# A change to a kernel

A Trainium2 kernel in raw Bass. Each change is traced through the code before it is run; then its result is given, and at the end why.

## The inputs

From the reference program:

~~~python
D_MODEL = 1024
BATCH = 1
SEQ = 256
DEPTH = 1
DA_HEADS = 4
DA_HEAD_DIM = 64
DA_WIDTH = DA_HEADS * 2 * DA_HEAD_DIM
SB_HEADS = 8
SB_HEAD_DIM = 64
SB_WIDTH = SB_HEADS * SB_HEAD_DIM
ROPE_THETA = 10000.0
Q_BLOCK = 128
IN_SIZES = (DA_WIDTH, DA_WIDTH, DA_WIDTH, SB_WIDTH, SB_WIDTH, SB_WIDTH, D_MODEL, D_MODEL)
IN_WIDTH = 3 * DA_WIDTH + 3 * SB_WIDTH + 2 * D_MODEL
N_EXPERTS = 32
TOP_K = 4
D_FF = D_MODEL
SWIGLU_LIMIT = 7.0
SWIGLU_ALPHA = 1.702
MOE_BLOCK = 256
NORM_EPS = 1e-5
kernel_name = "hybrid_diffattn_stickbreak_moe"
_drawn_inputs = setup_inputs
def setup_inputs(seed: int = 0) -> dict:
    key = jax.random.key(seed)
    ks = jax.random.split(key, 24)
    f32 = jnp.float32
    L, D, E, F = DEPTH, D_MODEL, N_EXPERTS, D_FF
    def nrm(k, shape, scale):
        return jax.random.normal(k, shape, f32) * scale
    return {
        "x": nrm(ks[0], (BATCH, SEQ, D), 1.0),
        "norm_mix_g": 1.0 + nrm(ks[1], (L, D), 0.01),
        "w_in": nrm(ks[2], (L, D, IN_WIDTH), D ** -0.5),
        "lambda_q1": nrm(ks[3], (L, DA_HEAD_DIM), 0.1),
        "lambda_k1": nrm(ks[4], (L, DA_HEAD_DIM), 0.1),
        "lambda_q2": nrm(ks[5], (L, DA_HEAD_DIM), 0.1),
        "lambda_k2": nrm(ks[6], (L, DA_HEAD_DIM), 0.1),
        "da_subln_g": 1.0 + nrm(ks[7], (L, 2 * DA_HEAD_DIM), 0.01),
        "w_da_out": nrm(ks[8], (L, DA_WIDTH, D), DA_WIDTH ** -0.5),
        "w_sb_out": nrm(ks[9], (L, SB_WIDTH, D), SB_WIDTH ** -0.5),
        "w_o": nrm(ks[10], (L, D, D), D ** -0.5),
        "norm_ffn_g": 1.0 + nrm(ks[11], (L, D), 0.01),
        "w_router": nrm(ks[12], (L, D, E), D ** -0.5),
        "b_router": nrm(ks[13], (L, E), 0.01),
        "w_gate": nrm(ks[14], (L, E, D, F), D ** -0.5),
        "b_gate": nrm(ks[15], (L, E, F), 0.01),
        "w_up": nrm(ks[16], (L, E, D, F), D ** -0.5),
        "b_up": nrm(ks[17], (L, E, F), 0.01),
        "w_down": nrm(ks[18], (L, E, F, D), F ** -0.5),
        "b_down": nrm(ks[19], (L, E, D), 0.01),
        "norm_final_g": 1.0 + nrm(ks[20], (D,), 0.01),
    }
def setup_inputs(seed=0):
    import zlib
    import numpy as np
    out = dict(_drawn_inputs(seed))
    spreads = {}
    factors = {'lambda_q2': 25.781,
     'da_subln_g': 3.667,
     'b_gate': 21.592,
     'b_up': 31.649,
     'b_down': 51.857,
     'norm_final_g': 200.0,
     'norm_ffn_g': 3.603,
     'b_router': 2.703}
    for name, (base, spread) in spreads.items():
        noise = np.random.default_rng([zlib.crc32(name.encode()), seed]).standard_normal(out[name].shape)
        drawn = base * np.exp(spread * noise) if base else spread * noise
        out[name] = __import__('jax').numpy.asarray(drawn.astype(out[name].dtype))
    for name, factor in factors.items():
        out[name] = (out[name] * factor).astype(out[name].dtype)
    return out
~~~

## The kernel

This version passes the check below. Parts that the changes do not touch are left out, as marked.

~~~python
from contextlib import ExitStack
import numpy as np
import concourse.bass as bass
import concourse.mybir as mybir
from concourse.alu_op_type import AluOpType as ALU
F32 = mybir.dt.float32
BF16 = mybir.dt.bfloat16
I32 = mybir.dt.int32
ACT = mybir.ActivationFunctionType
AX = mybir.AxisListType
P = 128
T = 256
NT = T // P
D = 1024
KC = D // P
# ... lines 16 to 18 left out
W512 = 512
E = 32
FF = 1024
TOP_K = 4
SLOTS = T // 4
ROUNDS = T // SLOTS
PAIRS = E // 2
PAIRS_PER_ITER = 2
ITERS = PAIRS // PAIRS_PER_ITER
SLOTS_AT_ALL = 12
SLOT_COLS = 4096
HEAD_LOADS = 14
LOADS_PER_PAIR = 12
LOADS_PER_ITER = PAIRS_PER_ITER * LOADS_PER_PAIR
# ... lines 33 to 36 left out
FIRST_COLS = T + W512
NEXT = E + 2
BQ = FF // (P // E)
NORM_EPS = 1e-5
# ... lines 41 to 57 left out
    for at in (1, T + 2):
# ... lines 59 to 69 left out
class Steps:
    def __init__(self, engine, semaphore, base=0):
        self.engine, self.semaphore, self.base, self.n = engine, semaphore, base, 0
    def step(self, instruction):
        instruction.then_inc(self.semaphore, 1)
        self.n += 1
    def settle(self):
        self.engine.wait_ge(self.semaphore, self.base + self.n)
QB, KB, VB, QA, KA, VA, GA0, GA1, GB0, GB1 = range(10)
STEP_OF_SLOT = [QB, KB, VB, QA, KA, VA, GA0, GA1, GB0, GB1]
HEAD_SLOT = {1: 1, 2: 2, 3: 3, 4: 4, 5: 5, 6: 6, 7: 7, 8: 1, 9: 2, 10: 3, 11: 5, 12: 4, 13: 6}
# ... lines 81 to 84 left out
    return 2 if n in HEAD_BEFORE else 1
def seven_banks(k):
# ... lines 87 to 93 stand in the diff
UNITS = LOADS_PER_PAIR // 2
START_FILL = 8
ASIDE_LOAD, ASIDE_FROM = 3, 3 * D
# ... lines 97 to 102 stand in the diff
def build(nc, x_d, first_d, lam_q1, lam_k1, lam_q2, lam_k2, subln_g, norm_ffn_g, w_router, b_router, b_gate, b_up,
          b_down4, norm_final_g, head_d, experts_d, const_d, out_d):
    ctx = ExitStack()
    with ctx:
        def sb(name, cols, dt=F32):
            return ctx.enter_context(nc.sbuf_tensor(name, [P, cols], dt))
        def sem(name):
            return ctx.enter_context(nc.semaphore(name))
        ring = sb("ring", SLOTS_AT_ALL * SLOT_COLS)
        def whole(s):
            at = SLOT_OF.index(s)
            return ring[:, at * SLOT_COLS:(at + 1) * SLOT_COLS]
# ... lines 115 to 119 left out
        xT_r = sb("xT", D)
# ... lines 121 to 147 left out
        x3 = x_t[:, :].rearrange("p (a n) -> p a n", a=NT)
        assert SLOT_OF.index(4) == SLOT_OF.index(10) + 1
        first = ring[:, SLOT_OF.index(10) * SLOT_COLS:SLOT_OF.index(10) * SLOT_COLS + KC + KC * FIRST_COLS]
# ... lines 151 to 175 left out
        xT = xT_r[:, :].rearrange("p (c s) -> p c s", c=KC)
        kbT = r_kv[:, 0:1024].rearrange("p (c t) -> p c t", c=4)
        vb3 = r_kv[:, 1024:2048].rearrange("p (a n) -> p a n", a=NT)
        out_w = [slot(HEAD_SLOT[12 + half], KC, W512) for half in range(2)]
        (w11, w12), (w21, w22) = [[out_w[half][:, 4 * k:4 * k + 4, :] for half in range(2)] for k in range(2)]
        w_sum2 = [r[:, :].rearrange("p (c n) -> p c n", c=2) for r in (g_r, xT_r)]
        (m11, m12), (m21, m22) = [[mixT[:, 4 * k:4 * k + 4, a * P:(a + 1) * P] for k in range(2)] for a in range(NT)]
# ... lines 183 to 188 stand in the diff
        bpart = [r[:, lo:lo + BQ].bitcast(BF16).rearrange("p (w n) -> p w n", w=2)
                 for r, lo in ((r_tb, 0), (r_wt, 0), (r_wt, BQ))]
# ... lines 191 to 226 left out
        ssq, table_junk, std, rstd = (small[:, 2 * k:2 * k + 2] for k in range(4))
# ... lines 228 to 235 left out
        nrd = small[:, 104:108]
        eps = small[:, 108:109]
# ... lines 238 to 244 stand in the diff
        sel_r, gs_r, gT_r = sb("sel", NT * P), sb("gs", NT * P), sb("g_T", NT * P)
        s_sel = sel_r[:, :].rearrange("p (a s) -> p a s", a=NT)
# ... lines 247 to 254 left out
        aside_w = aside.rearrange("p (k n) -> p k n", k=2)
# ... lines 256 to 264 left out
        ps = ctx.enter_context(nc.psum_tensor("ps", [P, 8 * W512], F32))
        def bank(b, n=1):
            return ps[:, b * W512:(b + n) * W512]
# ... lines 268 to 271 left out
        Y_B = 4
        slot_loaded = [sem(f"slot_loaded{s}") for s in range(SLOTS_AT_ALL)]
        unit_loaded = [sem(f"unit_loaded{m}") for m in range(UNITS)]
# ... lines 275 to 281 stand in the diff
        w_sums, m_sums, out_read = sem("w_sums"), sem("m_sums"), sem("out_read")
# ... lines 283 to 286 left out
        ld_bd4, ld_gfin, ld_bias, ld_bias3 = sem("ld_bd4"), sem("ld_gfin"), sem("ld_bias"), sem("ld_bias3")
        stored = sem("stored")
# ... lines 289 to 291 left out
        rstd_ready = sem("rstd_ready")
# ... lines 293 to 314 left out
        bias_parts, nr_ready, ssq1_ready, ssq2_ready = (sem(n) for n in (
# ... lines 316 to 328 stand in the diff
            engine.wait_ge(nr_ready, 1)
            rounds = engine.value_load(nr_i[0:1, 0:1], min_val=1, max_val=ROUNDS)
            with engine.If(rounds > 1):
# ... lines 332 to 343 left out
        def _(sp_):
            def load_first():
                for c in range(KC):
                    lo = KC + c * FIRST_COLS if c else 0
                    hi = KC + (c + 1) * FIRST_COLS
                    sp_.dma_start(first[:, lo:hi], first_d[:, lo:hi]).then_inc(ld_first[c], 16)
            def small_loads():
                sp_.dma_start(cst2, const_d[:, C_SEED:C_KEEP]).then_inc(ld_const, 16)
                sp_.dma_start(rope_t, const_d[:, C_ROPE:C_ROPE + 2 * T]).then_inc(ld_const, 16)
                sp_.dma_start(iota, const_d[:, C_IOTA:C_IOTA + SLOTS]).then_inc(ld_const, 16)
# ... lines 354 to 369 left out
            for n in HEAD_ORDER:
# ... lines 371 to 381 left out
                sp_.dma_start(whole(HEAD_SLOT[n]), head_v[n - 1]).then_inc(slot_loaded[HEAD_SLOT[n]], 16)
            def load_half(row, p, first_pair=False):
                m, odd = divmod(p, 2)
                cols = slice(odd * SLOT_COLS, (odd + 1) * SLOT_COLS)
                sp_.dma_start(whole(SLOT_OF[p]), experts_v[row][:, cols]
                              ).then_inc(unit_loaded[m] if odd and not first_pair else slot_loaded[SLOT_OF[p]], 16)
            def load_columns(row, p, lo, hi, loaded):
                at = (p % 2) * SLOT_COLS
                sp_.dma_start(whole(SLOT_OF[p])[:, lo:hi], experts_v[row][:, at + lo:at + hi]).then_inc(loaded, 16)
            def load_unit(row, m):
                sp_.dma_start(unit(m), experts_v[bass.ds(row, 1)].rearrange("k p n -> (k p) n")
                              ).then_inc(unit_loaded[m], 16)
# ... lines 394 to 397 left out
            def load_by_halves(row, p):
                load_columns(row, p, 0, SLOT_COLS // 2, closing_rows[p])
                load_columns(row, p, SLOT_COLS // 2, SLOT_COLS,
                             unit_loaded[p // 2] if p % 2 else slot_loaded[SLOT_OF[p]])
            def load_iteration(i, it, opening=False, closing=False):
                for q in range(PAIRS_PER_ITER):
                    if i is None and q == 0:
                        continue
# ... lines 406 to 417 stand in the diff
                        if n == PAIRS_PER_ITER and m == 0:
                            for p, loaded in enumerate((third_even, unit_loaded[0])):
                                sp_.wait_ge(load_used, n * LOADS_PER_PAIR + p + 1)
                                load_columns(row, p, 0, SLOT_COLS, loaded)
# ... lines 422 to 433 stand in the diff
                                             unit_loaded[m])
                                continue
# ... lines 436 to 441 stand in the diff
                                load_last(row)
                            else:
                                load_half(row, p)
# ... lines 445 to 448 left out
            for p in range(lower):
                sp_.wait_ge(*slot_free[SLOT_OF[p]])
# ... lines 451 to 457 left out
            sp_.wait_ge(*slot_free[HEAD_SLOT[13]])
# ... lines 459 to 463 left out
            sp_.wait_ge(*slot_free[SLOT_OF[LOADS_PER_PAIR - 1]])
# ... lines 465 to 471 left out
            load_iteration(1, 1, opening=True)
            with sp_.Fori(2, ITERS - 1) as i:
                load_iteration(i, i)
            load_iteration(ITERS - 1, ITERS - 1, closing=True)
# ... lines 476 to 487 stand in the diff
            nc.gpsimd.memset(ones, 1.0)
# ... lines 489 to 504 left out
            pool.wait_ge(ld_gfin, 16)
            for a in range(NT):
                pool.wait_ge(y_added, a + 1)
                nc.gpsimd.tensor_tensor(xg[:, a * W512:(a + 1) * W512], x3[:, a, 0:W512], gfin[:, 0:W512],
                                        ALU.mult).then_inc(fin_g, 1)
        @block.scalar
        def _(act):
# ... lines 512 to 617 left out
            nc.scalar.activation(oT[:, 0:2, :], bank(4).rearrange("p (c t) -> p c t", c=2), ACT.Copy,
                                 scale=g_sub8).then_inc(oT_act, 1)
# ... lines 620 to 627 left out
            def router_input(a, b, turn):
                act.wait_ge(tx_done, turn)
# ... lines 630 to 636 left out
            nc.scalar.activation(sq_junk, x3[:, 0, :], ACT.Square, accum_out=ssq[:, 0:1]).then_inc(ssq2_ready, 1)
# ... lines 638 to 641 left out
            nc.scalar.activation(sq_junk[:, 0:W512], x3[:, 1, W512:D], ACT.Square,
                                 accum_out=ssq_half).then_inc(ssq2_ready, 1)
            router_input(1, 1, 3)
            act.wait_ge(ssq2_ready, 2)
            for k, total in enumerate((ssq_third, ssq[:, 1:2])):
                act.wait_ge(x1, 3 + k)
                act.wait_ge(ssq2_ready, 2 + k)
                nc.scalar.activation(sq_junk[:, 0:T], x3[:, 1, k * T:(k + 1) * T], ACT.Square,
                                     accum_out=total).then_inc(ssq2_ready, 1)
            act.wait_ge(ssq2_ready, 4)
            act.wait_ge(bias_ready, 1)
            nc.scalar.activation(std[:, 1:2], ssq[:, 1:2], ACT.Sqrt, scale=1.0 / D, bias=root_bias).then_inc(std2_ready, 1)
# ... lines 654 to 659 stand in the diff
                nc.scalar.activation(table_junk, ones_row, ACT.Sqrt)
            def expert_iteration(i, it, closing=False):
                for q in range(PAIRS_PER_ITER):
                    n = it * PAIRS_PER_ITER + q
                    first, second = pair_bank(q), pair_bank(q + 1)
                    act.wait_ge(g_clipped, n + 1)
                    nc.scalar.activation(sg_s, g_s, ACT.Sigmoid, scale=ALPHA).then_inc(sig_ready, 1)
# ... lines 667 to 669 left out
                    nc.scalar.copy(g_T, bank(first)[:, 0:T]).then_inc(gt_ready, 1)
                    for b in range(2):
                        act.wait_ge(ht_done, n * 2 + b + 1)
                        nc.scalar.copy(hTm[:, 4 * b:4 * b + 4, :],
                                       bank(second + b).rearrange("p (c s) -> p c s", c=4)).then_inc(hT_ready, 1)
                    used = it * LOADS_PER_ITER + LOADS_PER_PAIR * (q + 1)
                    act.wait_ge(load_used, used + LOADS_PER_PAIR - 2)
                    nc.scalar.copy(o_s[:, 0:W512], bank(first)).then_inc(o_ready, 1)
                    if closing and q == PAIRS_PER_ITER - 1:
                        act.wait_ge(load_used, used + LOADS_PER_PAIR - 1)
                        nc.scalar.copy(o_s[:, W512:W512 + W256], bank(first + 1)[:, 0:W256]).then_inc(o_third, 1)
                        act.wait_ge(load_used, used + LOADS_PER_PAIR)
                        nc.scalar.copy(o_s[:, W512 + W256:D], bank(second)[:, 0:W256]).then_inc(o_ready, 1)
                    else:
                        act.wait_ge(load_used, used + LOADS_PER_PAIR)
                        nc.scalar.copy(o_s[:, W512:D], bank(first + 1)).then_inc(o_ready, 1)
            with act.Fori(0, ITERS - 1) as i:
# ... lines 687 to 710 stand in the diff
            for c in range(KC):
# ... lines 712 to 722 left out
            nc.vector.tensor_tensor(sums[0], sums[0], sums[1], ALU.add).then_inc(summed, 1)
# ... lines 724 to 741 left out
            for k in range(2):
                nc.vector.tensor_tensor_reduce(
                    out=r_w[:, 2048 + k * HD:2048 + (k + 1) * HD], in0=lam_in[:, 2 * k * HD:(2 * k + 1) * HD],
                    in1=lam_in[:, (2 * k + 1) * HD:(2 * k + 2) * HD], scale=1.0, scalar=0.0, op0=ALU.mult, op1=ALU.add,
                    accum_out=lam4[:, k:k + 1]).then_inc(lam_dot, 1)
# ... lines 747 to 1185 left out
            def gathered_part(n_value, part, done):
                b, chunks = GATHER_PARTS[part]
                lo, hi = chunks[0], chunks[-1] + 1
# ... lines 1189 to 1195 left out
            for a in range(NT):
                dve.wait_ge(ex_ready, a + 1)
                own.step(nc.vector.tensor_tensor_reduce(out=ex[:, a, :], in0=ex[:, a, :], in1=mask[:, a, :], scale=1.0,
                                                        scalar=0.0, op0=ALU.mult, op1=ALU.add,
                                                        accum_out=rt[:, 6 + a:7 + a]))
# ... lines 1201 to 1221 left out
            def expert_iteration(i, it, closing=False):
                steps = Steps(dve, dve_own, it * DVE_STEPS_PER_ITER + base)
                for q in range(PAIRS_PER_ITER):
                    n = it * PAIRS_PER_ITER + q
                    pair = i * PAIRS_PER_ITER + q
                    first, second = pair_bank(q), pair_bank(q + 1)
                    dve.wait_ge(load_used, it * LOADS_PER_ITER + LOADS_PER_PAIR * (q + 1) + 4)
                    nc.vector.tensor_scalar(g_s, bank(first, 2), LIMIT, None, ALU.min).then_inc(g_clipped, 1)
# ... lines 1230 to 1237 left out
                    dve.wait_ge(sig_ready, n + 1)
                    steps.step(nc.vector.tensor_tensor(g_s, g_s, sg_s, ALU.mult))
# ... lines 1240 to 1249 stand in the diff
                        nc.vector.scalar_tensor_tensor(out=g_s[:, cols], in0=u_s[:, cols], scalar=1.0, in1=g_s[:, cols],
                                                       op0=ALU.add, op1=ALU.mult).then_inc(act_ready, 1)
                    if not (closing and q == PAIRS_PER_ITER - 1):
                        gathered(n + 2, first)
                assert steps.n == DVE_STEPS_PER_ITER
            dve.wait_ge(sc_done, SC_AHEAD)
            with dve.Fori(0, ITERS - 1) as i:
                expert_iteration(i, i)
            expert_iteration(ITERS - 1, ITERS - 1, closing=True)
            def next_round(r):
                nc.vector.tensor_scalar(rkx, rkx, -float(SLOTS), None, ALU.add).then_inc(rank_moved, 1)
                dve.wait_ge(rank_moved, r)
# ... lines 1262 to 1295 stand in the diff
            def wait_slot(n):
                pe.wait_ge(slot_loaded[HEAD_SLOT[n]], 16 * head_turn(n))
# ... lines 1298 to 1607 left out
            def biases(n, which, banks):
                for half in range(2):
                    mm(bank(banks + half), oh[n % 2][0:3 * E, :], bias3[0:3 * E, which, half * W512:(half + 1) * W512],
                       start=True, stop=False, skip_group_check=True)
# ... lines 1612 to 1620 left out
            def start_y():
                pe.wait_ge(gates_T_ready, 1)
                pe.wait_ge(ld_bd4, 16)
                for r in range(4):
# ... lines 1625 to 1632 stand in the diff
                        pe.wait_ge(early_rows, 16)
                    if first_pair and m == ASIDE_LOAD:
                        pe.wait_ge(aside_loaded, 16)
                    if first_pair and s == HEAD_SLOT[12]:
                        pe.wait_ge(early_lower, 16)
                    if last_pair and m in CLOSING_HALVED:
# ... lines 1639 to 1653 stand in the diff
                        if m == ASIDE_LOAD - 1 and q == 1:
# ... lines 1655 to 1683 stand in the diff
                                    gather_second_tokens(3, gat_mid)
                                if m == 2:
                                    gather_first_tokens(4)
# ... lines 1687 to 1704 stand in the diff
                        last = nc.tensor.transpose(bank(first)[:, a * P:(a + 1) * P], gs[:, a, :], ident)
                    last.then_inc(gt_done, 1)
                pe.wait_ge(oh_ready, n + 1)
# ... lines 1708 to 1728 stand in the diff
                        rows = slice(k * SLOTS, (k + 1) * SLOTS)
                        last = mm(out(rows), hTm[:, c, rows], weights[k], start=c == 0, stop=c == KC - 1,
                                  skip_group_check=True)
                    return last
                def scatter(a, lo, hi):
                    half = lo // W512
                    at = half * W512
                    return mm(bank(Y_B + 2 * a + half)[:, lo - at:hi - at], g_T[:, a * P:(a + 1) * P], o_s[:, lo:hi],
                              start=False, stop=True, skip_group_check=True)
                def half_of_columns(half):
                    for m in range(2):
                        w = loaded(8 + 2 * half + m).rearrange("p (c k n) -> p c k n", c=4, k=2)
                        if half == 0:
# ... lines 1742 to 1748 stand in the diff
                                transpose_hidden(1)
                        last.then_inc(load_used, 1)
                def right_columns():
                    loaded(LOADS_PER_PAIR - 2)
# ... lines 1753 to 1756 left out
                    last.then_inc(load_used, 2)
                def closing_quarter(g, bank_of):
                    m = LOADS_PER_PAIR - 2 + g
                    w = loaded(m).rearrange("p (c k n) -> p c k n", c=KC, k=2)
                    for c in range(KC):
# ... lines 1762 to 1771 stand in the diff
                half_of_columns(0)
                if last_pair:
# ... lines 1774 to 1782 stand in the diff
                else:
                    if q == 0:
                        half_of_columns(1)
                    else:
                        right_columns()
# ... lines 1788 to 1803 stand in the diff
                gather(pair_bank(1), range(KC))
            rounds_after_first(pe, expert_iteration, resume=gather_again)
def rotary_columns():
    return np.arange(W512).reshape(2, 4, 2, HD // 2).transpose(0, 2, 1, 3).reshape(W512)
# ... lines 1808 to 1812 left out
    for n, step in enumerate(STEP_OF_SLOT):
        c0 = STEP_COLS[step]
        if step in (QA, KA):
# ... lines 1816 to 1820 left out
    for half in range(2):
        out[12 + half] = by_partition(a["w_o"], slice(half * W512, (half + 1) * W512))
    return out[1:].reshape((HEAD_LOADS - 1) * P, SLOT_COLS)
def first_operands(a):
    x_cols = by_partition(a["x"].reshape(T, D)[::-1].T, slice(0, T)).reshape(P, KC, T)
    w_cols = by_partition(a["w_in"], slice(STEP_COLS[QB], STEP_COLS[QB] + W512)).reshape(P, KC, W512)
    gains = a["norm_mix_g"].reshape(KC, P).T
# ... lines 1828 to 1838 stand in the diff
    import concourse.bacc as bacc
# ... lines 1840 to 1867 left out
~~~

## The check

Each version is built for the chip and then run in the instruction-level simulator with its race detector on. The run must end, and the outputs must be finite and agree with the reference within bounds. A version can fail by a data race, a semaphore race, a deadlock, NaN or inf, wrong values, a read of memory that it has not written, or a refusal by the build. The simulator fills memory that was never written with NaN and refuses most reads of bytes that still belong to an earlier tile.

## Change 1, to the kernel above

~~~diff
--- before.py
+++ after.py
@@ -87,7 +87,7 @@
     return 0, 3 if k % 2 else 1, 2
 STEP_COLS = {QA: 0, KA: 512, VA: 1024, QB: 1536, KB: 2048, VB: 2560, GA0: 3072, GA1: 3584, GB0: 4096, GB1: 4608}
 DVE_STEPS_PER_ITER = 6
-SC_PER_PAIR = 4
+SC_PER_PAIR = 6
 SC_AHEAD = SC_PER_PAIR - 1
 SLOT_OF = [7, 1, 8, 0, 2, 9, 3, 5, 10, 4, 6, 11]
 assert sorted(SLOT_OF) == list(range(SLOTS_AT_ALL))
@@ -97,6 +97,8 @@
 HALVED = 5
 W256 = W512 // 2
 CLOSING_HALVED = (7, 8, 9, 10)
+SPLIT_UNITS = (4, 5)
+ACT_LOADS = 2
 SECOND_PAIR_LOADS = [5, 4, 3, 2, 2, 2]
 def unit_count(n, m):
     return (n - 1 + SECOND_PAIR_LOADS[m]) * 16
@@ -183,6 +185,7 @@
         m_sum1 = carve(r_va, 0, W512).rearrange("p (c t) -> p c t", c=4)
         gfin = whole(SLOT_OF[0])[:, 0:D]
         xg = whole(SLOT_OF[0])[:, D:2 * D]
+        fin_products = whole(SLOT_OF[1])[:, W512:2 * W512]
         qaT = r_qa[:, 1024:2048].rearrange("p (c t) -> p c t", c=4)
         sgb = r_qa[:, :].rearrange("p (c t) -> p c t", c=KC)
         braw = r_ob[:, 0:2 * BQ].rearrange("p (w n) -> p w n", w=2)
@@ -238,7 +241,7 @@
         ssq_half, root_bias = small[:, 109:110], small[:, 110:111]
         ssq_third = small[:, 111:112]
         fin_ssq, fin_bias = ossq[:, 0:4], ossq[:, 4:6]
-        fin_junk = whole(SLOT_OF[1])[:, 0:D].bitcast(BF16)
+        fin_junk = whole(SLOT_OF[1])[:, 0:W512].bitcast(BF16)
         nr_i = sb("nr_i", 1, I32)
         gx = sb("gx", NT * E)[:, :].rearrange("p (a n) -> p a n", a=NT)
         rkx = sb("rkx", NT * NEXT)[:, :].rearrange("p (a n) -> p a n", a=NT)
@@ -275,7 +278,8 @@
         third_even = sem("third_even")
         ld_part = [sem(f"ld_part{c}") for c in range(KC)]
         ld_first, closing_rows, last_quarters = ld_part, dict(zip(CLOSING_HALVED, ld_part)), ld_part[4:7]
-        even_right, o_third, stored_left = sem("even_right"), sem("o_third"), sem("stored_left")
+        o_third, stored_left = sem("o_third"), sem("stored_left")
+        fin_left_squared = sem("fin_left_squared")
         load_used = sem("load_used")
         early_rows, first_rows_used = sem("early_rows"), sem("first_rows_used")
         early_lower = sem("early_lower")
@@ -316,13 +320,12 @@
             "bias_parts", "nr_ready", "ssq1_ready", "ssq2_ready"))
         sel_ready, oh_ready, gat_done, xT_ready, gat_first, xT_first = (sem(n) for n in (
             "sel_ready", "oh_ready", "gat_done", "xT_ready", "gat_first", "xT_first"))
-        up_half = sem("up_half")
         g_clipped, gs_ready, gt_done, gt_ready, sig_ready, act_ready = (sem(n) for n in (
             "g_clipped", "gs_ready", "gt_done", "gt_ready", "sig_ready", "act_ready"))
         ht_done, hT_ready, o_ready, sc_done, y_added = (sem(n) for n in (
             "ht_done", "hT_ready", "o_ready", "sc_done", "y_added"))
-        fin_std, fin_done, fin_left, fin_g, fin_bias_ready = (sem(n) for n in (
-            "fin_std", "fin_done", "fin_left", "fin_g", "fin_bias_ready"))
+        fin_std, fin_done, fin_left, fin_g, fin_sums_ready = (sem(n) for n in (
+            "fin_std", "fin_done", "fin_left", "fin_g", "fin_sums_ready"))
         head_v = head_d.rearrange("(u p) n -> u p n", p=P)
         experts_v = experts_d.rearrange("(u p) n -> u p n", p=P)
         def rounds_after_first(engine, body, before=None, resume=None, after=None):
@@ -406,12 +409,7 @@
                     n = it * PAIRS_PER_ITER + q
                     for m in range(UNITS):
                         row = ((0 if i is None else i) * PAIRS_PER_ITER + q) * UNITS + m
-                        if q == 0 and m == UNITS - 1:
-                            for p, loaded in ((2 * m, even_right), (2 * m + 1, unit_loaded[m])):
-                                sp_.wait_ge(load_used, n * LOADS_PER_PAIR + p + 1)
-                                load_columns(row, p, 0, SLOT_COLS, loaded)
-                            continue
-                        if not (closing and q or i is None or (opening and n == PAIRS_PER_ITER and m == 0)):
+                        if not (closing and (q or m in SPLIT_UNITS) or i is None or (opening and n == PAIRS_PER_ITER and m == 0)):
                             sp_.wait_ge(load_used, n * LOADS_PER_PAIR + 2 * m + 2)
                             load_unit(row, m)
                             continue
@@ -422,12 +420,11 @@
                             continue
                         for p in (2 * m, 2 * m + 1):
                             if i is None and p < HALVED:
-                                sp_.wait_ge(first_rows_used, p + 2 if p else 1)
                                 if p == 0:
+                                    sp_.wait_ge(first_rows_used, 1)
                                     load_columns(row, p, 0, D, unit_loaded[m])
-                                    sp_.wait_ge(first_rows_used, 2)
-                                    load_columns(row, p, D, 2 * D, unit_loaded[m])
-                                else:
+                                elif p > ACT_LOADS:
+                                    sp_.wait_ge(first_rows_used, p + 2)
                                     load_columns(row, p, 0, SLOT_COLS // 2, unit_loaded[m])
                                 sp_.wait_ge(load_used, n * LOADS_PER_PAIR + p + 1)
                                 load_columns(row, p, SLOT_COLS // 2, ASIDE_FROM if p == ASIDE_LOAD else SLOT_COLS,
@@ -436,6 +433,8 @@
                             sp_.wait_ge(load_used, n * LOADS_PER_PAIR + p + 1)
                             if i is None:
                                 load_columns(row, p, 0, SLOT_COLS, unit_loaded[m])
+                            elif q == 0:
+                                load_half(row, p)
                             elif p in CLOSING_HALVED:
                                 load_by_halves(row, p)
                             elif p == LOADS_PER_PAIR - 1:
@@ -476,12 +475,11 @@
             rounds = rounds_after_first(sp_, load_iteration)
             sp_.wait_ge(ht_done, rounds * (2 * PAIRS))
             sp_.dma_start(gfin, norm_final_g.partition_broadcast(P)).then_inc(ld_gfin, 16)
-            for k, (a, half) in enumerate(((0, 0), (0, 1), (1, 1))):
-                cols = slice(half * W512, (half + 1) * W512)
-                sp_.wait_ge(fin_done, k + 1)
-                sp_.dma_start(out_d[a * P:(a + 1) * P, cols], x3[:, a, cols]).then_inc(stored, 16)
-            sp_.wait_ge(stored, 16 * 3)
-            sp_.wait_ge(stored_left, 16)
+            for a in range(NT):
+                sp_.wait_ge(fin_done, a + 1)
+                sp_.dma_start(out_d[a * P:(a + 1) * P, W512:D], x3[:, a, W512:D]).then_inc(stored, 16)
+            sp_.wait_ge(stored, 16 * NT)
+            sp_.wait_ge(stored_left, 16 * NT)
         @block.gpsimd
         def _(pool):
             nc.gpsimd.memset(eps, NORM_EPS)
@@ -654,6 +652,12 @@
             for a in range(NT):
                 act.wait_ge(neg_top, a + 1)
                 nc.scalar.activation(ex[:, a, :], lg[:, a, 0:E], ACT.Exp, bias=rt[:, 4 + a:5 + a]).then_inc(ex_ready, 1)
+            for p in range(ACT_LOADS + 1):
+                lo, hi = (0, SLOT_COLS // 2) if p else (D, 2 * D)
+                at = (p % 2) * SLOT_COLS
+                act.wait_ge(first_rows_used, p + 2)
+                act.dma_start(whole(SLOT_OF[p])[:, lo:hi], experts_v[UNITS + p // 2][:, at + lo:at + hi]
+                              ).then_inc(unit_loaded[p // 2], 16)
             act.wait_ge(g4_done, 1)
             nc.scalar.copy(gates_T, bank(5)[:, 0:P]).then_inc(gates_T_ready, 1)
             def load_root_table():
@@ -687,24 +691,22 @@
                 expert_iteration(i, i)
             expert_iteration(ITERS - 1, ITERS - 1, closing=True)
             rounds_after_first(act, expert_iteration, after=load_root_table)
-            def final_squares(a, half):
-                act.wait_ge(y_added, 2 * half + a + 1)
-                nc.scalar.activation(fin_junk[:, (2 * a + half) * W512:(2 * a + half + 1) * W512],
-                                     x3[:, a, half * W512:(half + 1) * W512], ACT.Square,
-                                     accum_out=fin_ssq[:, 2 * a + half:2 * a + half + 1]).then_inc(ssq1_ready, 1)
+            act.wait_ge(y_added, 2 * NT + 1)
+            nc.scalar.activation(fin_junk[:, 0:W512], x3[:, 0, W512:D], ACT.Square,
+                                 accum_out=fin_ssq[:, 2:3]).then_inc(ssq1_ready, 1)
             for a in range(NT):
-                final_squares(a, 0)
+                if a == 0:
+                    act.wait_ge(ssq1_ready, 1)
+                act.wait_ge(fin_sums_ready, a + 1)
+                nc.scalar.activation(std[:, a:a + 1], fin_ssq[:, 2 + a:3 + a], ACT.Sqrt, scale=1.0 / D,
+                                     bias=fin_bias[:, a:a + 1]).then_inc(fin_std, 1)
             for a in range(NT):
-                final_squares(a, 1)
-                act.wait_ge(ssq1_ready, 3 + a)
-                act.wait_ge(fin_bias_ready, a + 1)
-                nc.scalar.activation(std[:, a:a + 1], fin_ssq[:, 2 * a + 1:2 * a + 2], ACT.Sqrt, scale=1.0 / D,
-                                     bias=fin_bias[:, a:a + 1]).then_inc(fin_std, 1)
-            act.wait_ge(rstd_ready, 2)
-            act.wait_ge(fin_g, 2)
-            nc.scalar.activation(x3[:, 1, 0:W512], xg[:, W512:D], ACT.Copy, scale=rstd[:, 1:2]).then_inc(fin_left, 1)
-            act.wait_ge(fin_left, 1)
-            act.dma_start(out_d[P:2 * P, 0:W512], x3[:, 1, 0:W512]).then_inc(stored_left, 16)
+                act.wait_ge(rstd_ready, a + 1)
+                act.wait_ge(fin_g, a + 1)
+                nc.scalar.activation(x3[:, a, 0:W512], xg[:, a * W512:(a + 1) * W512], ACT.Copy,
+                                     scale=rstd[:, a:a + 1]).then_inc(fin_left, 1)
+                act.wait_ge(fin_left, a + 1)
+                act.dma_start(out_d[a * P:(a + 1) * P, 0:W512], x3[:, a, 0:W512]).then_inc(stored_left, 16)
         @block.vector
         def _(dve):
             own = Steps(dve, dve_own)
@@ -1240,10 +1242,7 @@
                     steps.settle()
                     for half in range(2):
                         cols = slice(half * W512, (half + 1) * W512)
-                        if half == 0:
-                            dve.wait_ge(up_half, n + 1)
-                        else:
-                            dve.wait_ge(load_used, it * LOADS_PER_ITER + LOADS_PER_PAIR * (q + 1) + 8)
+                        dve.wait_ge(load_used, it * LOADS_PER_ITER + LOADS_PER_PAIR * (q + 1) + 6 + 2 * half)
                         steps.step(nc.vector.tensor_scalar(u_s[:, cols], bank(second + half), LIMIT, -LIMIT, ALU.min,
                                                            ALU.max))
                         steps.settle()
@@ -1262,34 +1261,40 @@
                 nc.vector.tensor_scalar(rt[:, 12:13], rkx[:, 0, 0:1], 0.0, None, ALU.mult)
             rounds = rounds_after_first(dve, expert_iteration, next_round,
                                         resume=lambda: gathered(PAIRS + 1, pair_bank(1)))
-            def add_experts(half):
+            def add_experts(k, a, lo, hi):
+                half = lo // W512
+                at = half * W512
+                dve.wait_ge(sc_done, rounds * (SC_PER_PAIR * PAIRS) + k)
+                nc.vector.tensor_tensor(x3[:, a, lo:hi], bank(Y_B + 2 * a + half)[:, lo - at:hi - at], x3[:, a, lo:hi],
+                                        ALU.add).then_inc(y_added, 1)
+            def final_squares(a, half):
                 cols = slice(half * W512, (half + 1) * W512)
-                for a in range(NT):
-                    dve.wait_ge(sc_done, rounds * (SC_PER_PAIR * PAIRS) + 2 * half + a)
-                    nc.vector.tensor_tensor(x3[:, a, cols], bank(Y_B + 2 * a + half), x3[:, a, cols],
-                                            ALU.add).then_inc(y_added, 1)
-            def half_bias(a):
-                dve.wait_ge(ssq1_ready, a + 1)
-                nc.vector.tensor_scalar(fin_bias[:, a:a + 1], fin_ssq[:, 2 * a:2 * a + 1], 1.0 / D, NORM_EPS, ALU.mult,
-                                        ALU.add).then_inc(fin_bias_ready, 1)
-            def final_root(a):
+                return nc.vector.tensor_tensor_reduce(
+                    out=fin_products, in0=x3[:, a, cols], in1=x3[:, a, cols], scale=1.0, scalar=0.0, op0=ALU.mult,
+                    op1=ALU.add, accum_out=fin_ssq[:, 2 * half + a:2 * half + a + 1])
+            final = Steps(dve, fin_left_squared)
+            for a in range(NT):
+                add_experts(a, a, 0, W512)
+            for a in range(NT):
+                dve.wait_ge(y_added, a + 1)
+                final.settle()
+                final.step(final_squares(a, 0))
+            final.settle()
+            nc.vector.tensor_scalar(fin_bias, fin_ssq[:, 0:2], 1.0 / D, NORM_EPS, ALU.mult,
+                                    ALU.add).then_inc(fin_sums_ready, 1)
+            for a in range(NT):
+                add_experts(2 + a, a, W512, W512 + W256)
+            for a in range(NT):
+                add_experts(4 + a, a, W512 + W256, D)
+            dve.wait_ge(y_added, 3 * NT)
+            final_squares(1, 1).then_inc(fin_sums_ready, 1)
+            dve.wait_ge(ld_gfin, 16)
+            for a in range(NT):
                 dve.wait_ge(fin_std, a + 1)
                 nc.vector.reciprocal(rstd[:, a:a + 1], std[:, a:a + 1]).then_inc(rstd_ready, 1)
                 dve.wait_ge(rstd_ready, a + 1)
-            def scaled_right(a):
                 nc.vector.scalar_tensor_tensor(out=x3[:, a, W512:D], in0=x3[:, a, W512:D], scalar=rstd[:, a:a + 1],
                                                in1=gfin[:, W512:D], op0=ALU.mult, op1=ALU.mult).then_inc(fin_done, 1)
-            add_experts(0)
-            for a in range(NT):
-                half_bias(a)
-            add_experts(1)
-            dve.wait_ge(ld_gfin, 16)
-            final_root(0)
-            dve.wait_ge(fin_g, 1)
-            nc.vector.tensor_scalar(x3[:, 0, 0:W512], xg[:, 0:W512], rstd[:, 0:1], None, ALU.mult).then_inc(fin_done, 1)
-            scaled_right(0)
-            final_root(1)
-            scaled_right(1)
         @block.tensor
         def _(pe):
             mm = nc.tensor.matmul
@@ -1625,8 +1630,15 @@
                     rows = slice(r * E, (r + 1) * E)
                     last = mm(bank(Y_B + r), gates_T[rows, :], bd4[rows, :], start=True, stop=True)
                 last.then_inc(sc_done, SC_AHEAD)
-            def expert_pair(n, q, first_pair=False, last_pair=False):
+            def expert_pair(n, q, first_pair=False, before_last=False, last_pair=False):
                 first, second = pair_bank(q), pair_bank(q + 1)
+                def whole_loaded(m):
+                    s = SLOT_OF[m]
+                    if first_pair or m % 2 == 0:
+                        turn = 1 if first_pair else 3 if last_pair and m // 2 in SPLIT_UNITS else 2
+                        pe.wait_ge(slot_loaded[s], (list(HEAD_SLOT.values()).count(s) + turn) * 16)
+                    else:
+                        pe.wait_ge(unit_loaded[m // 2], unit_count(n, m // 2))
                 def loaded(m):
                     s = SLOT_OF[m]
                     if first_pair and m == LOADS_PER_PAIR - 1:
@@ -1639,15 +1651,8 @@
                         pe.wait_ge(closing_rows[m], 32)
                     elif last_pair and m == LOADS_PER_PAIR - 1:
                         pe.wait_ge(last_quarters[0], 32)
-                    elif first_pair or last_pair:
-                        if first_pair or m % 2 == 0:
-                            pe.wait_ge(slot_loaded[s], (list(HEAD_SLOT.values()).count(s) + (1 if first_pair else 2)) * 16)
-                        else:
-                            pe.wait_ge(unit_loaded[m // 2], unit_count(n, m // 2))
-                    elif q == 0 and m == LOADS_PER_PAIR - 2:
-                        pe.wait_ge(even_right, n * 8)
-                    elif q == 0 and m == LOADS_PER_PAIR - 1:
-                        pe.wait_ge(unit_loaded[m // 2], unit_count(n, m // 2))
+                    elif first_pair or last_pair or before_last and m // 2 in SPLIT_UNITS:
+                        whole_loaded(m)
                     elif m % 2 == 0:
                         if m == 0 and q == 0:
                             pe.wait_ge(third_even, 16)
@@ -1655,29 +1660,19 @@
                             pe.wait_ge(aside_next, 16)
                         pe.wait_ge(unit_loaded[m // 2], unit_count(n, m // 2))
                     return whole(s)
-                def second_half_loaded(m):
-                    s = SLOT_OF[m]
-                    if m % 2:
-                        pe.wait_ge(unit_loaded[m // 2], unit_count(n, m // 2))
-                    else:
-                        pe.wait_ge(slot_loaded[s], (list(HEAD_SLOT.values()).count(s) + 2) * 16)
-                def gate_or_up(which, banks):
-                    if which == 1 or not first_pair:
-                        biases(q, which, banks)
+                def gate(banks):
+                    if not first_pair:
+                        biases(q, 0, banks)
                     for m in range(4):
-                        w = loaded(4 * which + m).rearrange("p (c h k n) -> p c h k n", c=2, h=2, k=2)
-                        if which == 0 and m == 3 and first_pair:
+                        w = loaded(m).rearrange("p (c h k n) -> p c h k n", c=2, h=2, k=2)
+                        if m == 3 and first_pair:
                             spread_gates()
-                        if which == 0 and first_pair:
+                        if first_pair:
                             pe.wait_ge(*((xT_first, 1), (xT_ready, 1), (xT_mid, 1), (xT_ready, 2))[m])
-                        elif which == 0 and m % 2 == 0:
+                        elif m % 2 == 0:
                             pe.wait_ge(xT_ready, n * 2 + 1 + m // 2)
-                        by_half = which == 1 and m == 3
-                        for c, half in (((0, 0), (1, 0), (0, 1), (1, 1)) if by_half and not last_pair else
-                                        ((0, 0), (0, 1), (1, 0), (1, 1))):
-                            if last_pair and by_half and (c, half) == (1, 0):
-                                second_half_loaded(4 * which + m)
-                            if first_pair and which == 0 and (c, half) == (1, 0):
+                        for c, half in ((0, 0), (0, 1), (1, 0), (1, 1)):
+                            if first_pair and (c, half) == (1, 0):
                                 if m == 0:
                                     pe.wait_ge(xT_first, 2)
                                 if m == 1:
@@ -1687,18 +1682,31 @@
                                     gather_second_tokens(4, gat_done)
                             for k in range(2):
                                 rows = slice(k * SLOTS, (k + 1) * SLOTS)
-                                weights = aside_w if first_pair and 4 * which + m == ASIDE_LOAD and c == half == 1 else w[:, c, half]
-                                last = mm(bank(banks + half)[rows, :], xT[:, 2 * m + c, rows],
-                                          weights[:, k], start=False,
+                                weights = aside_w if first_pair and m == ASIDE_LOAD and c == half == 1 else w[:, c, half]
+                                last = mm(bank(banks + half)[rows, :], xT[:, 2 * m + c, rows], weights[:, k], start=False,
                                           stop=m == 3 and c == 1, skip_group_check=True)
-                            if by_half and (c, half) == (1, 0):
-                                last.then_inc(up_half, 1)
-                            if first_pair and (4 * which + m < HALVED and (c, half) == (0, 1) or
-                                               4 * which + m == 0 and (c, half) == (0, 0)):
+                            if first_pair and ((c, half) == (0, 1) or m == 0 and (c, half) == (0, 0)):
                                 last.then_inc(first_rows_used, 1)
                         last.then_inc(load_used, 1)
-                        if which == 1 and m == 1:
+                def up(banks):
+                    biases(q, 1, banks)
+                    for m in range(4):
+                        half = m // 2
+                        w = loaded(4 + m).rearrange("p (c k n) -> p c k n", c=4, k=2)
+                        for c in range(4):
+                            if last_pair and 4 + m in CLOSING_HALVED and c == 2:
+                                whole_loaded(4 + m)
+                            for k in range(2):
+                                rows = slice(k * SLOTS, (k + 1) * SLOTS)
+                                last = mm(bank(banks + half)[rows, :], xT[:, 4 * (m % 2) + c, rows], w[:, c, k],
+                                          start=False, stop=m % 2 == 1 and c == 3, skip_group_check=True)
+                            if first_pair and 4 + m < HALVED and c == 1:
+                                last.then_inc(first_rows_used, 1)
+                        last.then_inc(load_used, 1)
+                        if m == 1:
                             transpose_gates()
+                        if m == 2:
+                            transpose_hidden(0)
                 def transpose_gates():
                     pe.wait_ge(gs_ready, n + 1)
                     for a in range(NT):
@@ -1708,21 +1716,19 @@
                 def gather_next():
                     pe.wait_ge(sel_ready, n + 2)
                     gather(first, range(KC))
-                gate_or_up(0, first)
-                if first_pair:
-                    start_y()
-                gate_or_up(1, second)
-                pe.wait_ge(gt_ready, n + 1)
-                if q == 1 and not last_pair:
-                    gather_next()
                 def transpose_hidden(b):
                     pe.wait_ge(act_ready, n * 2 + b + 1)
                     for c in range(4 * b, 4 * b + 4):
                         last = nc.tensor.transpose(bank(second + b)[:, (c % 4) * P:(c % 4 + 1) * P],
                                                    g_s[:, c * P:(c + 1) * P], ident)
                     last.then_inc(ht_done, 1)
-                transpose_hidden(0)
+                gate(first)
+                if first_pair:
+                    start_y()
+                up(second)
+                pe.wait_ge(gt_ready, n + 1)
                 if q == 1 and not last_pair:
+                    gather_next()
                     pe.wait_ge(xT_ready, n * 2 + 4)
                 def down(weights, out, c):
                     for k in range(2):
@@ -1742,7 +1748,7 @@
                             pe.wait_ge(hT_ready, n * 2 + m + 1)
                         for c in range(4):
                             if last_pair and c == 2:
-                                second_half_loaded(8 + 2 * half + m)
+                                whole_loaded(8 + 2 * half + m)
                             last = down([w[:, c, k, :] for k in range(2)], lambda rows: bank(first + half)[rows, :],
                                         4 * m + c)
                             if half == m == 0 and c == 1:
@@ -1762,10 +1768,12 @@
                         if g == 0 and c == KC // 2:
                             pe.wait_ge(o_ready, n * 2 + 1)
                             scatter(0, 0, W512).then_inc(sc_done, 1)
-                            second_half_loaded(m)
+                            whole_loaded(m)
                         if g == 1 and c in (2, 4):
                             pe.wait_ge(last_quarters[c // 2], 32)
                         if g == 1 and c == 6:
+                            pe.wait_ge(o_third, 1)
+                            scatter(0, W512, W512 + W256).then_inc(sc_done, 1)
                             pe.wait_ge(unit_loaded[UNITS - 1], unit_count(n, UNITS - 1))
                         last = down([w[:, c, k, :] for k in range(2)], lambda rows: bank(bank_of)[rows, 0:W256], c)
                     last.then_inc(load_used, 1)
@@ -1774,9 +1782,7 @@
                     closing_quarter(0, first + 1)
                     scatter(1, 0, W512).then_inc(sc_done, 1)
                     closing_quarter(1, second)
-                    pe.wait_ge(o_third, 1)
-                    for a in range(NT):
-                        scatter(a, W512, W512 + W256)
+                    scatter(1, W512, W512 + W256).then_inc(sc_done, 1)
                     pe.wait_ge(o_ready, n * 2 + 2)
                     for a in range(NT):
                         scatter(a, W512 + W256, D).then_inc(sc_done, 1)
@@ -1788,16 +1794,19 @@
                     for half in range(2):
                         pe.wait_ge(o_ready, n * 2 + half + 1)
                         for a in range(NT):
-                            scatter(a, half * W512, (half + 1) * W512).then_inc(sc_done, 1)
+                            last = scatter(a, half * W512, (half + 1) * W512)
+                    last.then_inc(sc_done, SC_PER_PAIR)
                 if q == 0:
                     gather_next()
             def expert_iteration(i, it):
                 for q in range(PAIRS_PER_ITER):
                     expert_pair(it * PAIRS_PER_ITER + q, q)
             expert_pair(0, 0, first_pair=True)
-            with pe.Fori(0, ITERS - 1) as i:
+            with pe.Fori(0, ITERS - 2) as i:
                 expert_pair(i * PAIRS_PER_ITER + 1, 1)
                 expert_pair(i * PAIRS_PER_ITER + 2, 0)
+            expert_pair(PAIRS - 3, 1)
+            expert_pair(PAIRS - 2, 0, before_last=True)
             expert_pair(PAIRS - 1, 1, last_pair=True)
             def gather_again():
                 pe.wait_ge(sel_ready, PAIRS + 1)
@@ -1828,11 +1837,11 @@
     return np.concatenate([gains, np.concatenate([x_cols, w_cols], 2).reshape(P, KC * FIRST_COLS)], 1)
 def expert_weights(a):
     out = np.empty((PAIRS, 3, 2, P, 4, 2, 2, W512), np.float32)
-    for w, name in enumerate(("w_gate", "w_up")):
-        out[:, w] = a[name].reshape(PAIRS, 2, 2, 4, P, 2, W512).transpose(0, 2, 4, 3, 5, 1, 6)
-    down = a["w_down"].reshape(PAIRS, 2, KC, P, 2, W512).transpose(0, 4, 3, 2, 1, 5)
-    out[:, 2] = down.reshape(out[:, 2].shape)
-    right = down[1::2, 1].reshape(PAIRS // 2, P, KC, 2, 2, W256).transpose(0, 1, 4, 2, 3, 5)
+    out[:, 0] = a["w_gate"].reshape(PAIRS, 2, 2, 4, P, 2, W512).transpose(0, 2, 4, 3, 5, 1, 6)
+    for w, name in ((1, "w_up"), (2, "w_down")):
+        columns = a[name].reshape(PAIRS, 2, KC, P, 2, W512).transpose(0, 4, 3, 2, 1, 5)
+        out[:, w] = columns.reshape(out[:, w].shape)
+    right = columns[1::2, 1].reshape(PAIRS // 2, P, KC, 2, 2, W256).transpose(0, 1, 4, 2, 3, 5)
     out[1::2, 2, 1] = right.reshape(out[1::2, 2, 1].shape)
     return out.reshape(PAIRS * UNITS * P, 2 * SLOT_COLS)
 def kernel(**inputs):
~~~

### Trace

1. The diff in order.
 - `SC_PER_PAIR` 4 to 6, so `SC_AHEAD` is 5.
 - New `SPLIT_UNITS`, `ACT_LOADS`; `fin_products`, smaller `fin_junk`.
 - Semaphores `even_right`, `up_half`, `fin_bias_ready` go; `fin_left_squared`, `fin_sums_ready` come.
 - SP: units 4 and 5 of pair 14 by halves; some first-half loads move to ACT; two right-half stores.
 - ACT: three DMAs; new final squares, roots and left stores.
 - DVE: `load_used` waits for up; final adds in half, quarter, quarter columns.
 - PE: `gate` and `up` split, `transpose_hidden(0)` earlier, new `sc_done` counts, pair 14 peeled.
 - Host: `w_up` by columns.

2. Weight layout. `columns` has shape (pair, half, P, KC, k, 512). One half's row holds 8*2*512 = 8192 elements, so load 4 is half 0 chunks 0-3, load 5 is half 0 chunks 4-7, and loads 6 and 7 are half 1. `up` uses `half = m // 2` and `xT[:, 4 * (m % 2) + c, rows]`, which matches. `right` reads `columns` after the loop, when it holds `w_down`. Correct.

3. Up waits on DVE. `load_used` starts one pair ahead: pair 0 load p brings 12+p+1. For n=0 half 0 the wait is 12+6 = 18, after loads 4 and 5; half 1 waits 20. Those are the loads that finish banks `second` and `second + 1`. For n=15 (it=7, q=1): 168+24+6 = 198 = 12*16+6. These waits replace `up_half`.

4. Does the early `transpose_hidden(0)` deadlock or overwrite? It waits `act_ready` 2n+1 after up m=2. DVE needs `load_used` +6 for that half, already given after m=1, and the sigmoid, which needs only gate. DVE reads bank `second` into `u_s` before `act_ready`, so the transpose follows that read. Up m=3 continues in `second + 1`, and `g_s` columns 0:512 are complete while half 1 works in 512:1024. ACT's `hTm` copy waits `ht_done`. No cycle, no overlap.

5. ACT loads. `first_rows_used` becomes 1 and 2 in gate m=0, then 3, 4, 5, and 6 in up m=0 at c=1. ACT waits 2, 3, 4; SP waits 1, 5, 6. Unit 0 still gets 5 completions (p=0: three, p=1: two), so the 80 for n=1 is a full total even with two issuers. ACT holds until gate m=2 before copying `gates_T`; PE needs `gates_T_ready` only in `start_y`, after gate. No printed gate m=0..2 wait depends on a later ACT instruction. `gathered_part` is on DVE; parts of the gather are left out.

6. Pair 14. For m=4 and 5 SP reaches `load_half`: loads 8 and 10 raise `slot_loaded` and loads 9 and 11 raise `unit_loaded`. `before_last` waits turn 2; pair 15 waits turn 3 for loads 8 and 10 and turn 2 for 0, 2, 4, 6. `unit_loaded` still rises 16 per pair. `Fori(0, 6)` covers pairs 1..12, then 13, 14 and 15 follow. Ordinary q=0 load 10 now waits the whole unit, covering load 11. The counts agree.

7. `sc_done`. `start_y` gives 5; each ordinary pair gives 6 on its last scatter. With one round, 95 stands before pair 15. Its scatters give: (0, left) 96, (1, left) 97, (0, third quarter) 98, (1, third quarter) 99, then 100 and 101. DVE waits 96+k for k=0..5, so each add sees its own scatter done. The wait that guards `g_T` reuse is not printed.

8. Final sums. `fin_ssq` columns 0 and 1 get left squares, 2 the ACT square, 3 `final_squares(1, 1)`. Each reuse of `fin_products` follows `final.settle()`. ACT's square waits `y_added` 5, reached after both quarters of token block 0. ACT waits `fin_sums_ready` 1 then 2, both from DVE in order, and its own `ssq1_ready` for column 2. `fin_junk` ends at column 256 of useful data, below `fin_products` at 512. Slot `SLOT_OF[1]` was last read by gate, before any final scatter. The two left stores share `stored_left`, waited only at 32.

9. Banks in the final adds: is a Y bank still written when DVE reads it? `add_experts(2 + a, a, W512, W512 + W256)` reads `bank(Y_B + 2 * a + half)[:, lo - at:hi - at]`: for a=0 bank 5 columns 0:256, for a=1 bank 7 columns 0:256. It starts at `sc_done` 98 and 99. PE later executes `scatter(a, W512 + W256, D)` for both a, writing bank 5 and bank 7 columns 256:512, all 128 partitions.

10. What orders those writes after the DVE reads? PE's only waits after 98 are `unit_loaded[UNITS - 1]` and `o_ready` n*2+2. `o_ready` comes from ACT after `load_used`, and that ACT chain waits nothing from DVE's adds. PE has no wait on `y_added`. So the DVE read of bank 5 and the PE write of bank 5 are unordered, and likewise bank 7. The columns are disjoint, but the Trainium skill's PSUM page says TensorE writing and VectorE reading one bank and quadrant together collide even on disjoint columns, and that the guard must be by bank.

11. Was it so before? The earlier DVE waited for the last quarter's scatter of each bank before `add_experts(1)` read bank 5 or 7, since the third-quarter scatters gave no `sc_done`. The split into quarters is what opens the overlap. `closing_quarter(1, second)` also keeps the output quarter in another bank than the one ACT reads, so banks are otherwise kept apart here.

12. How near in time? After 99, PE waits for ACT's 256-column copy of `second`; DVE then adds 256 columns for a=0 and a=1 in turn. Each takes some hundreds of ns by the skill's formulas, so the a=1 read of bank 7 can coincide with the closing scatters. An order-based detector reports it on any schedule.

13. Forecast: layout, counts and waits close elsewhere. The one open access is DVE's quarter read of banks 5 and 7 against PE's last scatters, a PSUM bank conflict. The doubt is whether the detector judges by bank or by bytes.

Verdict before the run: it fails with a data race (chance of passing: 34 in 100).

### Result

The version failed with a data race.

~~~text
PsumBankConflict: PSUM bank conflict (core 0): PE WRITE(ps) and the earlier DVE READ(ps) both use PSUM bank 5, partitions 0-31, and nothing orders them: the earlier instruction is DVE instruction #609 and engine PE is only synchronized with DVE instructions through #601.
Prior Instruction I-2111 : DVE TensorTensor wait:S[sc_done]>=R[DVE_tmp_2108] out=[dt.float32@x_set+512:[[2048, 128], [1, 256]]] in=[dt.float32@ps_set+2560:[[4096, 128], [1, 256]], dt.float32@x_set+512:[[2048, 128], [1, 256]]] op=AluOpType.add  update:S[y_added]++1
Current Instruction I-4062 :  PE Matmult wait:S[o_ready]>=32 out=[dt.float32@ps_set+2816:[[4096, 128], [1, 256]]] in=[dt.float32@g_set+768:[[1024, 128], [1, 256]], dt.float32@g_T_set:[[256, 128], [1, 128]]] start_tensor_calc=False stop_tensor_calc=True tile_size=(128, 128) tile_position=(0, 0)  update:S[sc_done]++1
~~~

## Trying a fix

Steps 9 and 10 found this: DVE #609, `x_set+512`, is the block 0 add after `sc_done` 98; the PE write at `ps_set+2816` is the 100th scatter, in bank 5. A y_added wait on PE would deadlock when rounds exceed one; DVE must instead wait for counts 100 and 101.

~~~diff
--- before.py
+++ after.py
@@ -1284,5 +1284,5 @@
                                     ALU.add).then_inc(fin_sums_ready, 1)
             for a in range(NT):
-                add_experts(2 + a, a, W512, W512 + W256)
+                add_experts(4 + a, a, W512, W512 + W256)
             for a in range(NT):
                 add_experts(4 + a, a, W512 + W256, D)
~~~

With one round, the third-quarter adds now wait for 100 and 101, the last scatters into banks 5 and 7, so every DVE read of those banks follows every PE write. The left adds use banks 4 and 6, already finished. PE waits for none of these adds, so no cycle appears, and `y_added` keeps its order and total of six. The remaining risk is a fault in the final squares, roots or stores that the stop at #609 hid; their printed waits close. Chance of passing: 86 in 100.

The patched version passed the check.

The pass confirms that waits for 100 and 101 clear the bank 5 conflict; bank 7 gets the same order, and no chip ran it. "the 100th scatter" is wrong: `start_y` and the ordinary pairs post several counts at once, so that scatter only raises `sc_done` to 100. The patch cures the fault but gives up the start of each third-quarter add before the last scatter into its bank. That a `y_added` wait on PE would deadlock with more rounds was not run: DVE's adds wait for a count that includes every round, and the body of `rounds_after_first` is largely left out. More than one round was not tested.

## Why change 1 failed

By the Trainium skill's PSUM page, two engines must be ordered per bank and quadrant; disjoint columns do not help. Before the change the third-quarter scatters posted no `sc_done`, so DVE read banks 5 and 7 only after the last scatter into each. Change 1 posts 98 and 99 on them and lets DVE read on those counts, while PE's last scatter into each bank waits for nothing that follows the read.

By the same page, if the accesses coincide a chip raises `PSUM_COLLISION` and the read mostly returns wrong data. Whether they coincide was not tried on a chip.

The trace in hindsight. The forecast was right, and steps 9 and 10 decided it. Step 12 places both third-quarter adds after 99; the block 0 add waits only for 98, so it can start before that. Recounted: 5 + 15*6 = 95 before the closing pair, then 96 to 101. Step 11 holds: the older code read these banks at its final counts, 66 and 67, after the last quarters.

The doubt left in step 13, whether the check goes by bank or by bytes, is settled: by bank and partitions. Steps 5 and 7 set aside left-out gather code and the unprinted reuse wait; the patched version keeps those parts.

To carry over. When a read of a PSUM bank is split so that its first part starts before the last matmul into that bank and the same quadrant, check what orders that read and that matmul, whichever comes first; disjoint columns do not keep TensorE and VectorE apart.
